# A change to a kernel

A Trainium2 kernel in raw Bass. Each change is traced through the code before it is run; then its result is given, and at the end why.

## The inputs

From the reference program:

~~~python
D_MODEL = 2048
BATCH = 1
SEQ = 512
DEPTH = 2
CHUNK = 64
HEAD_DIM = 64
D_MIX = D_MODEL
A_HEADS = (D_MIX // 2) // HEAD_DIM
A_WIDTH = A_HEADS * HEAD_DIM
A_LEFT_CHUNKS = 8
A_BAND = (A_LEFT_CHUNKS + 1) * CHUNK
MAX_REL_DIST = 128
B_HEADS = (D_MIX - A_WIDTH) // HEAD_DIM
B_WIDTH = B_HEADS * HEAD_DIM
B_KV_HEADS = max(1, B_HEADS // 8)
B_KV_WIDTH = B_KV_HEADS * HEAD_DIM
B_WINDOW = 128
B_BAND_CHUNKS = max(1, B_WINDOW // CHUNK)
B_BAND = B_BAND_CHUNKS * CHUNK
ROPE_THETA = 10000.0
EPS = 1e-6
NEG = -1e30
COL_SIZES = [A_WIDTH, A_WIDTH, A_WIDTH, A_WIDTH, B_WIDTH, B_KV_WIDTH, B_KV_WIDTH, B_WIDTH]
D_IN = sum(COL_SIZES)
SPLITS = [int(v) for v in np.cumsum(COL_SIZES)[:-1]]
kernel_name = "hybrid_chunked_relbias_swa_sink_gated"
_drawn_inputs = setup_inputs
def setup_inputs(seed: int = 0) -> dict:
    key = jax.random.key(seed)
    ks = jax.random.split(key, 8)
    x = jax.random.normal(ks[0], (BATCH, SEQ, D_MODEL), jnp.float32)
    norm_g = 1.0 + 0.02 * jax.random.normal(ks[1], (DEPTH, D_MODEL), jnp.float32)
    w_in = jax.random.normal(ks[2], (DEPTH, D_MODEL, D_IN), jnp.float32) * (D_MODEL ** -0.5)
    a_rel_bias = 0.1 * jax.random.normal(ks[3], (DEPTH, A_HEADS, 2 * MAX_REL_DIST + 1), jnp.float32)
    b_sinks = 0.5 * jax.random.normal(ks[4], (DEPTH, B_HEADS), jnp.float32)
    w_out = jax.random.normal(ks[5], (DEPTH, D_MIX, D_MODEL), jnp.float32) * (D_MIX ** -0.5)
    final_norm_g = 1.0 + 0.02 * jax.random.normal(ks[6], (D_MODEL,), jnp.float32)
    return {"x": x, "norm_g": norm_g, "w_in": w_in, "a_rel_bias": a_rel_bias,
            "b_sinks": b_sinks, "w_out": w_out, "final_norm_g": final_norm_g}
def setup_inputs(seed=0):
    import zlib
    import numpy as np
    out = dict(_drawn_inputs(seed))
    spreads = {}
    factors = {'norm_g': 8.0, 'a_rel_bias': 8.0, 'b_sinks': 8.0, 'final_norm_g': 2.79}
    for name, (base, spread) in spreads.items():
        noise = np.random.default_rng([zlib.crc32(name.encode()), seed]).standard_normal(out[name].shape)
        drawn = base * np.exp(spread * noise) if base else spread * noise
        out[name] = __import__('jax').numpy.asarray(drawn.astype(out[name].dtype))
    for name, factor in factors.items():
        out[name] = (out[name] * factor).astype(out[name].dtype)
    return out
~~~

## The kernel

This version passes the check below. Parts that the changes do not touch are left out, as marked.

~~~python
from contextlib import ExitStack
import numpy as np
import concourse.bass as bass
from concourse import mybir
F32 = mybir.dt.float32
F32R = mybir.dt.float32r
ALU = mybir.AluOpType
ACT = mybir.ActivationFunctionType
P = 128
SEQ = 512
D_MODEL = 2048
DEPTH = 2
HEAD_DIM = 64
CHUNK = 64
A_WIDTH = 1024
B_WIDTH = 1024
KV_WIDTH = 128
REL = 257
EPS = 1e-6
ROPE_THETA = 10000.0
SCALE = HEAD_DIM ** -0.5
NEG = -1e30
LOWEST = 3.0e38
KT = D_MODEL // P
QT = SEQ // P
PAIRS = A_WIDTH // P
PTS = 4
KC = KT // PTS
A_SLOTS = 4 * PAIRS
IN_TILES = (4 * A_WIDTH + 2 * B_WIDTH + 2 * KV_WIDTH) // P
OUT_TILES = D_MODEL // P
TILES = IN_TILES + OUT_TILES
W_PAD = 2
E_A = 8
E_B = 4
E_LAYER = PAIRS * (E_A + E_B)
V_LAYER = PAIRS + 1
ROPES = PAIRS + 1
ROWS_LAYER = 2 * (PAIRS - 1) * (PTS - 1)
PV_A = (6, 11)
PV_B = (5, 7)
TURN_A = tuple(range(2, 2 + E_A))
TURN_B = (2, 3, 5, 6)
N_SET = 7
X_TILES = (2, 2, 4, 4, 4)
X_FIRST = tuple(sum(X_TILES[:c]) for c in range(len(X_TILES)))
OUT_KS = (range(0, 3), range(3, 6), range(6, 10), range(10, KT - 1))
POOL_OUT = [2, 5, 8, 11, 14]
VECTOR_OUT = [k for k in range(KT) if k not in POOL_OUT]
EXT = 640
PT_STEP = 384
PT_B = 896
PT_COLS = 2 * PT_B
N_CONST = 5
def trunk(nc, xT, w, rb, sinks, gains, cos, sin, eye, flip, ext, xs, out):
    with ExitStack() as ctx:
        def sb(name, shape, dt=F32):
            return ctx.enter_context(nc.sbuf_tensor(name, shape, dt))
        def bank(name):
            return ctx.enter_context(nc.psum_tensor(name, [P, SEQ], F32))
        def sem(name):
            return ctx.enter_context(nc.semaphore(name))
        act_hi = sb("act_hi", [P, KT, SEQ], F32R)
        act_lo = sb("act_lo", [P, KT, SEQ], F32R)
        xy = sb("xy", [P, KT, SEQ])
        w_raw = sb("w_raw", [P, 2, KT * P])
        w_hi = sb("w_hi", [P, 2, KT * P], F32R)
# ... lines 68 to 76 left out
        temp = sb("temp", [P, 7, SEQ])
        rstd = sb("rstd", [P, SEQ])
        r_cols = sb("r_cols", [P, QT])
        cos_sb = sb("cos_sb", [P, SEQ])
        sin_sb = sb("sin_sb", [P, SEQ])
        eye_sb = sb("eye_sb", [P, P])
        flip_sb = sb("flip_sb", [P, P])
        ones_sb = sb("ones_sb", [P, P])
        mask_b = sb("mask_b", [P, 192])
        gain_sb = sb("gain_sb", [P, (DEPTH + 1) * KT])
# ... lines 87 to 101 left out
        acc = [t_graw, t_gate]
        ext_sb = temp[0:2 * PAIRS * DEPTH, 0:2, :].rearrange("p a b -> p (a b)")[:, 0:EXT]
        a_v = v_st[:, 0:1024].rearrange("p (t c) -> p t c", t=QT)
        b_v = v_st[:, :].rearrange("p (g t c) -> p g t c", g=2, t=QT)
        ps_proj = [bank("ps_proj0"), bank("ps_proj1")]
        ps_s = [bank("ps_s0"), bank("ps_s1")]
        ps_t = [bank("ps_t0"), bank("ps_t1")]
        ps_o = [bank("ps_o0"), bank("ps_o1")]
        const_in = sem("const_in")
# ... lines 111 to 118 left out
        x_ready = sem("x_ready")
        x_stored = sem("x_stored")
        h_hi_done = sem("h_hi_done")
        h_lo_done = sem("h_lo_done")
        w_hi_done = sem("w_hi_done")
        w_lo_done = sem("w_lo_done")
        proj_done = sem("proj_done")
        rows_done = sem("rows_done")
        part_done = sem("part_done")
        proj_free = sem("proj_free")
        sq_done = sem("sq_done")
        sq_even_done = sem("sq_even_done")
        nsink_set = sem("nsink_set")
        acc_done = [sem("acc_done0"), sem("acc_done1")]
        ms_done = sem("ms_done")
        sqrt_done = sem("sqrt_done")
        root_done = sem("root_done")
        spread_done = sem("spread_done")
        rstd_done = sem("rstd_done")
        last_rstd_done = sem("last_rstd_done")
        tanh_done = sem("tanh_done")
        gate_done = sem("gate_done")
        q_hi_done = sem("q_hi_done")
        q_done = sem("q_done")
        k_hi_done = sem("k_hi_done")
        k_done = sem("k_done")
        swapped = sem("swapped")
        rope_cos = sem("rope_cos")
        rope_done = sem("rope_done")
        v_turned = sem("v_turned")
        v_hi_done = sem("v_hi_done")
        v_done = sem("v_done")
        strips_in = sem("strips_in")
        s_done = sem("s_done")
        biased = sem("biased")
        exp_done = sem("exp_done")
        den_done = sem("den_done")
        rden_done = sem("rden_done")
        normed = sem("normed")
        turned = sem("turned")
        pt_hi_done = sem("pt_hi_done")
        pt_done = sem("pt_done")
        o_done = sem("o_done")
        o_half = sem("o_half")
        o_sum = sem("o_sum")
        y_done = sem("y_done")
        y_hi_done = sem("y_hi_done")
        y_lo_done = [sem("y_lo_done0"), sem("y_lo_done1")]
        res_in = [sem("res_in0"), sem("res_in1")]
        pads_zero = sem("pads_zero")
        sink_copied = sem("sink_copied")
        out_made = [sem("out_made0"), sem("out_made1")]
        gained = sem("gained")
        carried = sem("carried")
        out_stored = sem("out_stored")
        xT_v = xT.rearrange("(k p) s -> p k s", p=P)
        xs_v = xs.rearrange("(k p) s -> k p s", p=P)
        w_v = w.rearrange("n p c -> (n p) c")
        block = ctx.enter_context(nc.Block())
        def tile0(L):
            return L * TILES
        def pair_a(L, a):
            return L * (2 * PAIRS) + a
        def pair_b(L, b):
            return L * (2 * PAIRS) + b + PAIRS
        def step_a(L, a):
            return L * E_LAYER + a * E_A
        def step_b(L, b):
            return L * E_LAYER + b * E_B + PAIRS * E_A
        def chunk(c):
            return slice(c * KC * P, (c + 1) * KC * P)
        def att_a(L, a):
            return "a", pair_a(L, a), L * V_LAYER + a, step_a(L, a), 0
        def att_b(L, b, kv):
            return "b", pair_b(L, b), L * V_LAYER + PAIRS, step_b(L, b), kv
        def xy_tile(j):
            if isinstance(j, int):
                return xy[:, j, :]
            return xy[:, bass.ds(j, 1), :].rearrange("p o s -> p (o s)")
        def turned_views(kind, pt, ps, e):
            if kind == "a":
                i = e % QT
                first = pt[:, i * P:(i + 1) * P]
                dst = bass.AP(tensor=first.tensor, offset=first.offset,
                              ap=[list(first.ap[0]), [PT_STEP, i + 1], [1, P]])
                return dst, ps[:, 0:(i + 1) * P].rearrange("p (k c) -> p k c", c=P)
            first = e // 2 * PT_B
            if e % 2 == 0:
                return pt[:, first:first + 384], ps[:, 0:384]
            return pt[:, first + 384:first + PT_B], ps[:, :]
        def sq_odd(j):
            return sq[1] if j % 4 == 3 else probs[:, 0, :]
        def carry_wait(eng):
            eng.sem_inc(carried, 1)
        @block.sync
        def _(sp):
            def prefetch(T, s):
                sp.wait_ge(w_lo_done, T * PTS + (s + 1) * PTS)
                sp.dma_start(w_raw[:, s % 2, :], w_v[bass.ds(T * P + (s + 2) * P, P), :]).then_inc(w_in[s % 2], 16)
            def load_strips(L, a):
                pair = ext[bass.ds((L * PAIRS + a) * 2, 2), :]
                top = bass.AP(tensor=pair.tensor, offset=pair.offset, ap=[[1, 64], [EXT, 2], [1, SEQ]])
                end = bass.AP(tensor=pair.tensor, offset=pair.offset + 64, ap=[[1, 64], [EXT, 2], [1, SEQ - CHUNK]])
                sp.dma_start(strips[0:64, :, :], top).then_inc(strips_in, 16)
                sp.dma_start(strips[64:P, :, 0:SEQ - CHUNK], end).then_inc(strips_in, 16)
            def load_residual(L, j, par):
                sp.dma_start(res[par], xs[bass.ds(L * (KT * P) + j * P, P), :]).then_inc(res_in[par], 16)
            def store_x(L, j):
                with sp.If(L < DEPTH - 1):
                    sp.wait_ge(x_ready, L * KT + (j + (KT + 1)))
                    sp.dma_start(xs[bass.ds(L * (KT * P) + (j + KT) * P, P), :], xy_tile(j)).then_inc(x_stored, 16)
            sp.dma_start(w_raw[:, 0, chunk(0)], w[0][:, chunk(0)]).then_inc(w_first[0], 16)
            sp.dma_start(gain_sb[:, :], gains).then_inc(gains_in, 16)
            for c, (k, n) in enumerate(zip(X_FIRST, X_TILES)):
                sp.dma_start(xy[:, k:k + n, :], xT_v[:, k:k + n, :]).then_inc(x_in[c], 16)
                if c + 1 < PTS:
                    sp.dma_start(w_raw[:, 0, chunk(c + 1)], w[0][:, chunk(c + 1)]).then_inc(w_first[c + 1], 16)
# ... lines 236 to 242 left out
            sp.dma_start(psink[:, :], sink_rows).then_inc(const_in, 16)
            for dst, src in ((cos_sb, cos), (sin_sb, sin), (eye_sb, eye), (flip_sb, flip)):
                sp.dma_start(dst[:, :], src).then_inc(const_in, 16)
            with sp.Fori(0, DEPTH) as L:
                T = tile0(L)
                for s in range(2):
                    prefetch(T, s)
                with sp.If(L < 1):
                    sp.dma_start(xs[0:D_MODEL, :], xT).then_inc(x_stored, 16)
                for s in range(2, 4):
                    prefetch(T, s)
# ... lines 254 to 261 left out
                with sp.Fori(1, PAIRS) as u:
                    for s in range(2):
                        prefetch(T + (u * 2 + (A_SLOTS + 2)), s)
                sp.wait_ge(q_done, pair_b(L, PAIRS))
                sp.wait_ge(x_stored, L * (16 * OUT_TILES) + 16)
                for s in range(2):
                    load_residual(L, s, s)
                for s in range(2):
                    prefetch(T + IN_TILES, s)
                with sp.Fori(1, OUT_TILES // 2) as o:
                    for s in range(2):
                        sp.wait_ge(x_ready, L * KT + (o * 2 + (s + KT - 1)))
                        load_residual(L, o * 2 + s, s)
                        store_x(L, o * 2 + (s - 2))
                        prefetch(T + (o * 2 + IN_TILES), s)
                for s in range(2):
                    store_x(L, OUT_TILES - 2 + s)
            for k in range(KT):
                if k in POOL_OUT:
                    sp.wait_ge(out_made[1], POOL_OUT.index(k) + 1)
                else:
                    sp.wait_ge(out_made[0], VECTOR_OUT.index(k) + 1)
                sp.dma_start(out[k * P:(k + 1) * P, :], xy[:, k, :]).then_inc(out_stored, 16)
            sp.wait_ge(out_stored, 16 * KT)
            sp.wait_ge(x_stored, 16 + (DEPTH - 1) * 16 * OUT_TILES)
        @block.tensor
        def _(pe):
            def product(dst, n, k, start, stop):
                wh = w_hi[:, n % 2, k * P:(k + 1) * P]
                wl = w_lo[:, n % 2, k * P:(k + 1) * P]
                pe.matmul(dst, wh, act_hi[:, k, :], start=start, stop=False)
                pe.matmul(dst, wh, act_lo[:, k, :], start=False, stop=False)
                return pe.matmul(dst, wl, act_hi[:, k, :], start=False, stop=stop)
            def project(T, s, pt, ks=None, ready=None, ps=None, count=False):
                ps = ps_proj[s % 2] if ps is None else ps
                ks = range(pt * KC, (pt + 1) * KC) if ks is None else ks
                for k in ks:
                    if k % KC == 0 or k == ks[0]:
                        pe.wait_ge(w_lo_done, T * PTS + (s * PTS + k // KC + 1))
                    if ready is not None:
                        ready(k)
                    last = k == KT - 1
                    mm = product(ps[:, :], s, k, k == 0, last)
                    if last:
                        mm.then_inc(proj_done, 1)
                if count:
                    mm.then_inc(rows_done, 1)
            def wait_bank(T, s):
                pe.wait_ge(proj_free, T + (s - 1))
            def turn_v(v):
                pe.wait_ge(proj_free, v)
                for t in range(QT):
                    mm = pe.transpose(ps_o[0][:, t * P:(t + 1) * P], t_v[:, t * P:(t + 1) * P], eye_sb[:, :])
                mm.then_inc(v_turned, 1)
            def scores_a(g, v, e0, e):
                h, i = divmod(e, QT)
                if e == 0:
                    pe.wait_ge(q_done, g + 1)
                    pe.wait_ge(k_done, v + 1)
                if e >= 2:
                    pe.wait_ge(biased, e0 + (e - 1))
                n = (i + 1) * P
                dst = ps_s[e % 2][:, 0:n]
                qs = q_st[:, h, i * P:(i + 1) * P]
                pe.matmul(dst, qs, k_hi2[:, h, 0:n], start=True, stop=False)
                pe.matmul(dst, qs, k_lo2[:, h, 0:n], start=False, stop=True).then_inc(s_done, 1)
            def turn_a(e0, e):
                i = e % QT
                pe.wait_ge(normed, e0 + (e + 1))
                if e >= 2:
                    pe.wait_ge(pt_done, e0 + (e - 1))
                for kt in range(i + 1):
                    mm = pe.transpose(ps_t[e % 2][:, kt * P:(kt + 1) * P], probs[:, e % 2, kt * P:(kt + 1) * P],
                                      flip_sb[:, :])
                mm.then_inc(turned, 1)
            def values_a(v, e0, h):
                if h == 0:
                    pe.wait_ge(v_done, v + 1)
                pe.wait_ge(pt_done, e0 + (h + 1) * QT)
                for kt in range(QT):
                    for part in (pt_hi, pt_lo):
                        mm = pe.matmul(ps_o[h][:, kt * P:SEQ], a_v[:, kt, h * P:(h + 1) * P],
                                       part[:, kt * (PT_STEP + P):kt * PT_STEP + SEQ],
                                       start=(kt == 0 and part is pt_hi), stop=(kt == QT - 1 and part is pt_lo))
                mm.then_inc(o_done, 1)
            def scores_b(g, v, e0, e, kv):
                h, j = divmod(e, 2)
# ... lines 349 to 353 left out
                for i in (2 * j, 2 * j + 1):
# ... lines 355 to 359 left out
                    mm = pe.matmul(dst, qs, k_lo2[:, kv, keys], start=False, stop=True)
                mm.then_inc(s_done, 1)
            def turn_b(e0, e):
                j = e % 2
# ... lines 364 to 367 left out
                for i in (2 * j, 2 * j + 1):
                    for half in range(2):
# ... lines 370 to 373 left out
                        c += P
                mm.then_inc(turned, 1)
            def values_b(v, e0, h, kv):
                if h == 0:
                    pe.wait_ge(v_done, v + 1)
                pe.wait_ge(pt_done, e0 + (h + 1) * 2)
                for kt in range(QT):
                    n = min(256, SEQ - kt * P)
                    for part in (pt_hi, pt_lo):
                        mm = pe.matmul(ps_o[h][:, kt * P:kt * P + n], b_v[:, kv, kt, h * 64:h * 64 + P],
                                       part[:, h * PT_B + kt * 256:h * PT_B + kt * 256 + n], start=(kt == 0 and part is pt_hi),
                                       stop=(kt == QT - 1 and part is pt_lo), skip_group_check=True)
                mm.then_inc(o_done, 1)
            def attend(att, p):
                if att is None:
                    return
                kind, g, v, e0, kv = att
                if kind == "a":
                    if p in PV_A:
                        values_a(v, e0, PV_A.index(p))
                    if p in TURN_A:
                        turn_a(e0, TURN_A.index(p))
                    if p < E_A:
                        scores_a(g, v, e0, p)
                else:
                    if p in TURN_B:
                        turn_b(e0, TURN_B.index(p))
                    if p in PV_B:
                        values_b(v, e0, PV_B.index(p), kv)
                    if p < E_B:
                        scores_b(g, v, e0, p, kv)
            def unit(T, slots, att, last_is_v):
                for s in range(slots):
                    wait_bank(T, s)
                    for pt in range(PTS):
                        p = s * PTS + pt
                        attend(att, p)
                        if last_is_v and p == 1:
                            turn_v(T)
                        project(T, s, pt, count=slots == 2 and s == 1 and pt < PTS - 1)
            def mean_square(L):
                for src, ready, count in ((acc[1], acc_done[1], L * (KT // 2 - 1) + (KT // 2 - 1)),
                                          (acc[0], acc_done[0], L * (KT // 2) + KT // 2),
                                          (sq[1], sq_done, L * KT + KT)):
                    pe.wait_ge(ready, count)
                    for t in range(QT):
                        mm = pe.matmul(ps_s[0][:, t:t + 1], src[:, t * P:(t + 1) * P], ones_sb[:, 0:1],
                                       start=src is acc[1] and t == 0, stop=src is sq[1] and t == QT - 1,
                                       skip_group_check=True)
                mm.then_inc(ms_done, 1)
            def spread(L, ps):
                pe.wait_ge(root_done, L + 1)
                for t in range(QT):
                    mm = pe.matmul(ps[:, t * P:(t + 1) * P], r_cols[:, t:t + 1].to_broadcast([P, P]), eye_sb[:, :],
                                   start=True, stop=True)
                mm.then_inc(spread_done, 1)
            pe.sem_inc(proj_done, 1)
            pe.sem_inc(rows_done, PTS - 1)
            pe.wait_ge(const_set, N_SET)
            with pe.Fori(0, DEPTH) as L:
                T = tile0(L)
                for s in range(4):
                    if s == 3:
                        wait_bank(T, s)
                    for pt in range(PTS):
                        if s == 2 and pt == 1:
                            spread(L, ps_s[1])
                        project(T, s, pt, ready=(lambda k: pe.wait_ge(h_lo_done, L * KT + (k + 1))) if s == 0 else None,
                                ps=ps_o[0] if s == 2 else None)
                    if s == 1:
                        mean_square(L)
                        pe.wait_ge(const_in, 16 * N_CONST)
                with pe.Fori(1, PAIRS) as u:
                    unit(T + u * 4, 4, att_a(L, u - 1), True)
                unit(T + A_SLOTS, 4, att_a(L, PAIRS - 1), True)
                unit(T + (A_SLOTS + 4), 2, att_b(L, 0, 0), True)
                with pe.Fori(2, PAIRS // 2 + 1) as u:
                    unit(T + (u * 2 + (A_SLOTS + 2)), 2, att_b(L, u - 1, 0), False)
                with pe.Fori(PAIRS // 2 + 1, PAIRS) as u:
                    unit(T + (u * 2 + (A_SLOTS + 2)), 2, att_b(L, u - 1, 1), False)
                O = T + IN_TILES
                last_att = att_b(L, PAIRS - 1, 1)
                def y_ready(k):
                    pe.wait_ge(y_lo_done[k % 2], L * (KT // 2) + (k // 2 + 1))
                wait_bank(O, 0)
# ... lines 459 to 461 left out
                for pt in range(PTS):
                    attend(last_att, pt)
                    for k, part in passes[pt * n:(pt + 1) * n]:
# ... lines 465 to 468 left out
                        if part == "lo":
                            y_ready(k)
                        mm = pe.matmul(ps_proj[0][:, :], (w_lo if part == "lo of w" else w_hi)[:, 0, k * P:(k + 1) * P],
                                       (act_lo if part == "lo" else act_hi)[:, k, :],
                                       start=k == 0 and part == "hi", stop=False)
                mm.then_inc(part_done, 1)
                wait_bank(O, 1)
                for pt in range(PTS):
                    attend(last_att, PTS + pt)
                    project(O, 1, pt, ks=OUT_KS[pt])
                for s in range(2):
                    project(O, s, PTS - 1, ks=[KT - 1], ready=y_ready if s == 0 else None)
                with pe.Fori(1, OUT_TILES // 2) as o:
                    for s in range(2):
                        pe.wait_ge(x_ready, L * KT + (o * 2 + (KT + s - 1)))
                        for pt in range(PTS):
                            project(O + o * 2, s, pt, count=s == 1 and pt < PTS - 1)
            mean_square(DEPTH)
            spread(DEPTH, ps_s[1])
            spread(DEPTH, ps_t[0])
        @block.scalar
        def _(act):
            def copy(dst, src, scale=1.0):
                return nc.scalar.activation(dst, src, ACT.Copy, scale=scale)
            def split_w(T, s, c, part=None):
                if c == 0:
                    act.wait_ge(w_in[s % 2], T * 8 + ((s - s % 2) * 8 + 16))
                if part is not None and c == 0:
                    act.wait_ge(part_done, part + 1)
                if c == (0 if part is None else PTS - 1):
                    act.wait_ge(proj_done, T + s)
                copy(w_hi[:, s % 2, chunk(c)], w_raw[:, s % 2, chunk(c)]).then_inc(w_hi_done, 1)
            def hi_v_a(v):
                act.wait_ge(v_turned, v + 1)
                copy(v_st[:, 0:1024].rearrange("p (t r c) -> p t r c", t=QT, c=64)[:, :, 0::3, :],
                     ps_o[0][:, :].rearrange("p (t r c) -> p t r c", t=QT, c=64)).then_inc(v_hi_done, 1)
            def hi_v_b(v):
                act.wait_ge(v_turned, v + 1)
                for kv in range(2):
                    src = ps_o[0][:, :].rearrange("p (t r c) -> p t r c", t=QT, c=64)[:, :, kv, :]
                    copy(b_v[:, kv, :, 0:64], src)
                    last = copy(b_v[:, kv, :, 128:192], src)
                last.then_inc(v_hi_done, 1)
            def hi_q(src_ready, g, reverse):
                src_ready()
                for h in range(2):
                    rows = slice(64 * h, 64 * h + 64)
                    dst = q_st[rows, h, :].rearrange("p (t c) -> p t c", t=QT)
                    src = t_q[rows, :].rearrange("p (t c) -> p t c", t=QT)
                    last = copy(dst, src[:, :, ::-1] if reverse else src, scale=SCALE)
                last.then_inc(q_hi_done, 1)
            def hi_k(src_ready):
                src_ready()
                for h in range(2):
                    for half in range(2):
                        last = copy(k_hi2[64 * half:64 * half + 64, h, :], t_k[64 * h:64 * h + 64, :])
                last.then_inc(k_hi_done, 1)
            def hi_p(kind, g, e0, e):
                if kind == "a" and e == QT:
                    act.wait_ge(o_done, g * 2 + 1)
                act.wait_ge(turned, e0 + (e + 1))
                dst, src = turned_views(kind, pt_hi[:, :], ps_t[e % 2], e)
                copy(dst, src).then_inc(pt_hi_done, 1)
            def softmax_a(e0, e, other):
                n = (e % QT + 1) * P
                row = probs[:, e % 2, 0:n]
                act.wait_ge(biased, e0 + (e + 1))
                nc.scalar.activation(row, row, ACT.Exp, bias=nmax[:, e % 2, 0:1], scale=-1.0,
                                     accum_out=psum_e[:, e % 2, 0:1]).then_inc(exp_done, 1)
                other()
                act.wait_ge(rden_done, e0 + (e + 1))
                copy(row, row, scale=rden[:, e % 2, 0:1]).then_inc(normed, 1)
            def softmax_b(e0, e, other):
                h, j = divmod(e, 2)
# ... lines 543 to 554 left out
            def half_out(g, h):
                act.wait_ge(o_done, g * 2 + (h + 1))
                copy(t_ot[64 * h:64 * h + 64, :], ps_o[h][64 - 64 * h:128 - 64 * h, :]).then_inc(o_half, 1)
            def gate(T, s, g):
                act.wait_ge(proj_free, T + (s + 1))
                nc.scalar.activation(t_gate, t_graw, ACT.Tanh).then_inc(tanh_done, 1)
            def attend(att, p, other=lambda: None):
                kind, g, v, e0, kv = att
                steps, turn, pv = (E_A, TURN_A, PV_A) if kind == "a" else (E_B, TURN_B, PV_B)
                if p in turn:
                    hi_p(kind, g, e0, turn.index(p))
                if p in pv:
                    half_out(g, pv.index(p))
                if p < steps:
                    (softmax_a if kind == "a" else softmax_b)(e0, p, other)
                else:
                    other()
            def square(L, j, half, par):
                act.wait_ge(x_ready, L * KT + (j + 1))
                act.wait_ge(acc_done[par], L * (KT // 2 - par) + half)
                nc.scalar.activation(sq[par], xy_tile(j), ACT.Square).then_inc(sq_done, 1)
# ... lines 576 to 604 left out
            def load_table(column):
                copy(scrap[:, column:column + 1], eps_sb[:, :])
            def root(L):
                act.wait_ge(ms_done, L + 1)
                nc.scalar.activation(r_cols[:, :], ps_s[0][:, 0:QT], ACT.Sqrt, scale=1.0 / D_MODEL,
                                     bias=eps_sb[:, 0:1]).then_inc(sqrt_done, 1)
# ... lines 611 to 613 left out
            act.wait_ge(w_first[0], 16)
            copy(w_hi[:, 0, chunk(0)], w_raw[:, 0, chunk(0)]).then_inc(w_hi_done, 1)
            with act.Fori(0, DEPTH) as L:
                T = tile0(L)
                load_table(1)
                for k in range(KT):
                    if k > 0 and k % KC == 0:
                        with act.If(L < 1):
                            act.wait_ge(w_first[k // KC], 16)
                            copy(w_hi[:, 0, chunk(k // KC)], w_raw[:, 0, chunk(k // KC)]).then_inc(w_hi_done, 1)
                    if k % KC == 0 and k // KC < PTS - 1:
                        act.wait_ge(rows_done, L * ROWS_LAYER + (k // KC + 1))
# ... lines 626 to 628 left out
                    nc.scalar.activation(act_hi[:, k, :], xy[:, k, :], ACT.Copy,
                                         scale=gain_sb[:, bass.ds(L * KT + k, 1)]).then_inc(h_hi_done, 1)
                for s in range(4):
                    for pt in range(PTS):
# ... lines 633 to 637 left out
                    if s == 0:
                        with act.If(L > 0):
                            square(L, KT - 1, KT // 2 - 1, 1)
                        with act.If(L < 1):
                            for j in range(1, KT, 2):
                                if j >= 5:
                                    act.wait_ge(acc_done[1], j // 2 - 1)
                                nc.scalar.activation(sq_odd(j), xy[:, j, :], ACT.Square).then_inc(sq_done, 2)
                with act.Fori(1, PAIRS) as u:
                    unit(T + u * 4, L, 4, att_a(L, u - 1), "va", ("a", pair_a(L, u), None))
# ... lines 648 to 655 left out
                O = T + IN_TILES
                att = att_b(L, PAIRS - 1, 1)
                def hi_y(k):
                    if k % KC == 0 and k // KC < PTS - 1:
                        act.wait_ge(rows_done, L * ROWS_LAYER + (ROWS_LAYER // 2 + k // KC + 1))
                    if k == KT - KC:
                        act.wait_ge(proj_done, O + 1)
                    if k in (0, KT - 2, KT - 1):
                        act.wait_ge(y_done, pair_b(L, PAIRS - 1) + {0: -1, KT - 2: 0, KT - 1: 1}[k])
                    copy(act_hi[:, k, :], xy[:, k, :]).then_inc(y_hi_done, 1)
                def hi_ys(first, last):
                    for k in range(first, last):
                        hi_y(k)
# ... lines 669 to 671 left out
                    def other():
                        hi_ys(*{0: (8, 10), 1: (13, 15)}.get(p, (0, 0)))
                        if 1 < p < PTS:
                            split_w(O, 1, p - 1)
                        if p > PTS:
                            split_w(O, 2, p - PTS - 1, L)
                    attend(att, p, other)
                    if p == 0:
                        hi_ys(10, 13)
                    if p == 1:
                        split_w(O, 1, 0)
                        gate(O, -1, att[1])
                    if p == PTS - 1:
                        split_w(O, 1, PTS - 1)
                hi_y(KT - 1)
                split_w(O, 2, PTS - 1, L)
                square(L + 1, 0, 0, 0)
                with act.Fori(1, OUT_TILES // 2) as o:
                    for s in range(2):
                        for pt in range(PTS):
                            split_w(O + o * 2, s + 1, pt)
                            if pt == 0:
                                square(L + 1, o * 2 + (s - 1), o + (s - 1), 1 - s)
            for k in POOL_OUT:
                nc.scalar.activation(xy[:, k, :], xy[:, k, :], ACT.Copy,
                                     scale=gain_sb[:, DEPTH * KT + k:DEPTH * KT + k + 1]).then_inc(gained, 1)
            square(DEPTH, OUT_TILES - 1, OUT_TILES // 2 - 1, 1)
            root(DEPTH)
            act.wait_ge(spread_done, DEPTH + 2)
            copy(rstd[:, :], ps_t[0][:, :]).then_inc(last_rstd_done, 1)
        @block.vector
        def _(dve):
            def low(dst, src, hi, scale=None):
                if scale is None:
                    return nc.vector.tensor_tensor(dst, src, hi, ALU.subtract)
                return nc.vector.scalar_tensor_tensor(out=dst, in0=src, scalar=scale, in1=hi, op0=ALU.mult,
                                                      op1=ALU.subtract)
            def split_w(T, s, c):
                dve.wait_ge(w_hi_done, T * PTS + (s * PTS + c + 1))
                low(w_lo[:, s % 2, chunk(c)], w_raw[:, s % 2, chunk(c)],
                    w_hi[:, s % 2, chunk(c)].bitcast(F32)).then_inc(w_lo_done, 1)
            def take(T, s, dst, scale=1.0, ps=None):
                dve.wait_ge(proj_done, T + (s + 2))
                nc.vector.scalar_tensor_tensor(out=dst, in0=(ps or ps_proj[s % 2])[:, :], scalar=scale, in1=rstd[:, :],
                                               op0=ALU.mult, op1=ALU.mult).then_inc(proj_free, 1)
            def swap(T, s, src):
                dve.wait_ge(proj_free, T + (s + 1))
                for r in range(4):
                    last = nc.vector.tensor_copy(t_sw[32 * r:32 * r + 32, :], src[32 * (r ^ 1):32 * (r ^ 1) + 32, :])
                last.then_inc(swapped, 1)
            def lo_q(g, reverse):
                dve.wait_ge(q_hi_done, g + 1)
                for h in range(2):
                    own, other = slice(64 * h, 64 * h + 64), slice(64 - 64 * h, 128 - 64 * h)
                    dst = q_st[other, h, :].rearrange("p (t c) -> p t c", t=QT)
                    hi = q_st[own, h, :].bitcast(F32).rearrange("p (t c) -> p t c", t=QT)
                    src = t_q[own, :].rearrange("p (t c) -> p t c", t=QT)
                    last = low(dst, src[:, :, ::-1] if reverse else src, hi, SCALE)
                last.then_inc(q_done, 1)
            def lo_k(v):
                dve.wait_ge(k_hi_done, v + 1)
                for h in range(2):
                    own = slice(64 * h, 64 * h + 64)
                    for half in range(2):
                        last = low(k_lo2[64 * half:64 * half + 64, h, :], t_k[own, :], k_hi2[own, h, :].bitcast(F32))
                last.then_inc(k_done, 1)
            def lo_v_a(v):
                dve.wait_ge(v_hi_done, v + 1)
                low(a_v[:, :, 64:192].rearrange("p t (r c) -> p t r c", r=2),
                    ps_o[0][:, :].rearrange("p (t r c) -> p t r c", t=QT, r=2),
                    v_st[:, 0:1024].bitcast(F32).rearrange("p (t r c) -> p t r c", t=QT, c=64)[:, :, 0::3, :]
                    ).then_inc(v_done, 1)
            def lo_v_b(v):
                dve.wait_ge(v_hi_done, v + 1)
                for kv in range(2):
                    last = low(b_v[:, kv, :, 64:128],
                               ps_o[0][:, :].rearrange("p (t r c) -> p t r c", t=QT, c=64)[:, :, kv, :],
                               v_st[:, :].bitcast(F32).rearrange("p (g t c) -> p g t c", g=2, t=QT)[:, kv, :, 0:64])
                last.then_inc(v_done, 1)
            def bias_a(v, i0, e0, e):
                n = (e % QT + 1) * P
                if e == 0:
                    dve.wait_ge(strips_in, i0 * 32 + 32)
                dve.wait_ge(s_done, e0 + (e + 1))
                carry_wait(dve)
                nc.vector.tensor_tensor_reduce(
                    out=probs[:, e % 2, 0:n], in0=ps_s[e % 2][:, 0:n], in1=strips[:, e // QT, SEQ - n:SEQ],
                    scale=-1.0, scalar=LOWEST, op0=ALU.add, op1=ALU.min,
                    accum_out=nmax[:, e % 2, 0:1]).then_inc(biased, 1)
            def bias_b(e0, e):
                h, j = divmod(e, 2)
                dve.wait_ge(s_done, e0 + (e + 1))
                carry_wait(dve)
                for t in range(2):
                    c0 = P if 2 * j + t == 0 else CHUNK
                    cols = slice(t * 256 + c0, t * 256 + 256)
                    last = nc.vector.tensor_tensor_reduce(
                        out=probs[:, e % 2, cols], in0=ps_s[e % 2][:, cols], in1=mask_b[:, c0 - CHUNK:192],
                        scale=-1.0, scalar=nsink_now[:, h:h + 1], op0=ALU.add, op1=ALU.min,
                        accum_out=nmax[:, e % 2, t:t + 1])
                last.then_inc(biased, 1)
            def invert(kind, e0, e, b_steps):
                dve.wait_ge(exp_done, e0 + (e + 1))
                if kind == "a":
                    nc.vector.reciprocal(rden[:, e % 2, 0:1], psum_e[:, e % 2, 0:1]).then_inc(rden_done, 1)
                else:
                    nc.vector.tensor_tensor(denom[:, e % 2, :], psum_e[:, e % 2, :], sink_e[:, e % 2, :],
                                            ALU.add).then_inc(den_done, 1)
                    dve.wait_ge(den_done, b_steps + (e + 1))
                    nc.vector.reciprocal(rden[:, e % 2, :], denom[:, e % 2, :]).then_inc(rden_done, 1)
            def lo_p(kind, e0, e):
                dve.wait_ge(pt_hi_done, e0 + (e + 1))
                dst, src = turned_views(kind, pt_lo[:, :], ps_t[e % 2], e)
                hi, _ = turned_views(kind, pt_hi[:, :].bitcast(F32), ps_t[e % 2], e)
                low(dst, src, hi).then_inc(pt_done, 1)
            def sum_halves(g, h, tile):
                dve.wait_ge(o_half, g * 2 + (h + 1))
                rows = slice(64 * h, 64 * h + 64)
                nc.vector.tensor_tensor(xy_rows(rows, tile), ps_o[h][rows, :], t_ot[rows, :],
                                        ALU.add).then_inc(o_sum, 1)
            def xy_rows(rows, j):
                if isinstance(j, int):
                    return xy[rows, j, :]
                return xy[rows, bass.ds(j, 1), :].rearrange("p o s -> p (o s)")
            def gated(g, tile):
                dve.wait_ge(o_sum, g * 2 + 2)
                dve.wait_ge(gate_done, g + 1)
                nc.vector.tensor_tensor(xy_tile(tile), xy_tile(tile), t_gate, ALU.mult).then_inc(y_done, 1)
            def gate(g):
                dve.wait_ge(tanh_done, g + 1)
                nc.vector.scalar_tensor_tensor(out=t_gate, in0=t_gate, scalar=1.0, in1=t_graw, op0=ALU.add,
                                               op1=ALU.mult).then_inc(gate_done, 1)
            def take_sinks(L, b):
                col = (L * PAIRS + b) * 2
                nc.vector.tensor_copy(nsink_now[:, :], nsink[:, bass.ds(col, 2)]).then_inc(sink_copied, 1)
                nc.vector.tensor_copy(psink_now[:, :], psink[:, bass.ds(col, 2)]).then_inc(sink_copied, 1)
                dve.wait_ge(sink_copied, col + 2)
# ... lines 809 to 884 left out
            def residual(L, j, half, par, n):
                dve.wait_ge(proj_done, n + 2)
                dve.wait_ge(res_in[par], (L * (OUT_TILES // 2) + half) * 16 + 16)
                nc.vector.tensor_tensor(xy_tile(j), ps_proj[par][:, :], res[par], ALU.add
                                        ).then_inc(x_ready, 1)
                dve.wait_ge(x_ready, L * KT + (KT + 1 + j))
                dve.sem_inc(proj_free, 1)
            def last_residual(L):
                dve.wait_ge(proj_done, tile0(L) + 1)
                dve.wait_ge(res_in[1], L * (OUT_TILES // 2 * 16))
                nc.vector.tensor_tensor(xy[:, KT - 1, :], ps_proj[1][:, :], res[1], ALU.add).then_inc(x_ready, 1)
                dve.wait_ge(x_ready, L * KT + KT)
                dve.sem_inc(proj_free, 1)
            def sum_odd(L, j, half, src=sq[1]):
                dve.wait_ge(sq_done, L * KT + (j + 1))
                if isinstance(half, int) and half == 0:
                    nc.vector.tensor_copy(acc[1], src).then_inc(acc_done[1], 1)
                else:
                    dve.wait_ge(acc_done[1], L * (KT // 2 - 1) + half)
                    nc.vector.tensor_tensor(acc[1], acc[1], src, ALU.add).then_inc(acc_done[1], 1)
            def invert_root(L):
                dve.wait_ge(sqrt_done, L + 1)
                nc.vector.reciprocal(r_cols[:, :], r_cols[:, :]).then_inc(root_done, 1)
            def take_rstd(L):
                dve.wait_ge(spread_done, L + 1)
                nc.vector.tensor_copy(rstd[:, :], ps_s[1][:, :]).then_inc(rstd_done, 1)
                dve.wait_ge(rstd_done, L + 1)
            nc.vector.memset(ones_sb[:, :], 1.0).then_inc(const_set, 1)
# ... lines 913 to 918 left out
            with dve.Fori(0, DEPTH) as L:
                T = tile0(L)
                for k in range(KT):
# ... lines 922 to 928 left out
                    low(act_lo[:, k, :], xy[:, k, :], act_hi[:, k, :].bitcast(F32),
                        gain_sb[:, bass.ds(L * KT + k, 1)]).then_inc(h_lo_done, 1)
                for s in range(4):
                    for pt in range(PTS):
# ... lines 933 to 939 left out
                    if s == 0:
                        with dve.If(L < 1):
# ... lines 942 to 945 left out
                            dve.wait_ge(const_in, 16 * N_CONST)
                            nc.vector.tensor_scalar(nsink[:, :], psink[:, :], -1.0, None, ALU.mult).then_inc(nsink_set, 1)
                            dve.wait_ge(nsink_set, 1)
                            for j in range(1, KT - 2, 2):
# ... lines 950 to 965 left out
                O = T + IN_TILES
                att = att_b(L, PAIRS - 1, 1)
                def lo_y(k):
                    if k % 2:
                        dve.wait_ge(y_hi_done, L * KT + (k + 1))
                        low(act_lo[:, k, :], xy[:, k, :], act_hi[:, k, :].bitcast(F32)).then_inc(y_lo_done[1], 1)
                for p in range(2 * PTS):
                    def other():
                        for k in {0: (1, 3), 1: (5, 7, 9), 2: (11, 13)}.get(p, ()):
                            lo_y(k)
                        if 1 < p < PTS:
                            split_w(O, 1, p - 1)
                        if p > PTS:
                            split_w(O, 2, p - PTS - 1)
# ... lines 980 to 990 left out
                split_w(O, 2, PTS - 1)
                for first in (True, False):
                    def body(o):
                        for s in range(2):
                            for pt in range(PTS):
                                if pt == 0:
                                    residual(L, o * 2 + (s - 1), o + (s - 1), 1 - s, O + (o * 2 + (s - 1)))
                                split_w(O + o * 2, s + 1, pt)
                                if pt == 1 and s == 0:
                                    sum_odd(L + 1, o * 2 - 1, o - 1)
                    if first:
                        body(1)
                    else:
                        with dve.Fori(2, OUT_TILES // 2) as o:
                            body(o)
            last_residual(DEPTH)
            invert_root(DEPTH)
            dve.wait_ge(spread_done, DEPTH + 1)
            for k in VECTOR_OUT:
                nc.vector.scalar_tensor_tensor(out=xy[:, k, :], in0=xy[:, k, :],
                                               scalar=gain_sb[:, DEPTH * KT + k:DEPTH * KT + k + 1], in1=ps_s[1][:, :],
                                               op0=ALU.mult, op1=ALU.mult).then_inc(out_made[0], 1)
        @block.gpsimd
        def _(pool):
            def sum_even(L, j, half):
                pool.wait_ge(sq_done, L * KT + (j + 1))
                if isinstance(half, int) and half == 0:
                    carry_wait(pool)
                    nc.gpsimd.tensor_copy(acc[0], sq[0]).then_inc(acc_done[0], 1)
                else:
                    pool.wait_ge(acc_done[0], L * (KT // 2) + half)
                    nc.gpsimd.tensor_tensor(acc[0], acc[0], sq[0], ALU.add).then_inc(acc_done[0], 1)
            def rope(n, src, r):
                pool.wait_ge(proj_free, n + 1)
                nc.gpsimd.tensor_tensor(t_cos, src, cos_sb[:, :], ALU.mult).then_inc(rope_cos, 1)
                pool.wait_ge(swapped, r + 1)
                nc.gpsimd.tensor_tensor(t_sw, t_sw, sin_sb[:, :], ALU.mult).then_inc(rope_cos, 1)
                pool.wait_ge(rope_cos, r * 2 + 2)
                nc.gpsimd.tensor_tensor(src, t_cos, t_sw, ALU.add).then_inc(rope_done, 1)
            for j in range(0, KT, 2):
                if j in X_FIRST:
                    pool.wait_ge(x_in[X_FIRST.index(j)], 16)
                dst = acc[0] if j == 0 else sq[0]
                if j >= 4:
                    pool.wait_ge(acc_done[0], j // 2)
                last = nc.gpsimd.tensor_tensor(dst, xy[:, j, :], xy[:, j, :], ALU.mult)
                if j == 0:
                    last.then_inc(acc_done[0], 1)
                else:
                    last.then_inc(sq_even_done, 1)
                    pool.wait_ge(sq_even_done, j // 2)
                    pool.wait_ge(acc_done[0], j // 2)
                    nc.gpsimd.tensor_tensor(acc[0], acc[0], sq[0], ALU.add).then_inc(acc_done[0], 1)
            pool.wait_ge(ext_made, 1)
            pool.dma_start(ext, ext_sb[:, :]).then_inc(ext_out, 16)
            pool.wait_ge(const_in, 16 * N_CONST)
            with pool.Fori(0, DEPTH) as L:
                B = tile0(L) + A_SLOTS
                rope(B + 1, t_q, L * ROPES)
                rope(B + 2, t_k, L * ROPES + 1)
                pool.wait_ge(turned, step_b(L, 0))
                carry_wait(pool)
                for c in (0, 256):
                    last = nc.gpsimd.memset(probs[:, :, c:c + CHUNK], 0.0)
                last.then_inc(pads_zero, 1)
                with pool.Fori(1, PAIRS) as b:
                    rope(B + (b * 2 + 2), t_q, L * ROPES + (b + 1))
                for k in range(0, KT, 2):
                    pool.wait_ge(y_hi_done, L * KT + (k + 1))
                    nc.gpsimd.tensor_tensor(act_lo[:, k, :], xy[:, k, :], act_hi[:, k, :].bitcast(F32),
                                            ALU.subtract).then_inc(y_lo_done[0], 1)
                sum_even(L + 1, 0, 0)
                with pool.Fori(1, OUT_TILES // 2) as o:
                    sum_even(L + 1, o * 2, o)
            pool.wait_ge(last_rstd_done, 1)
            for i, k in enumerate(POOL_OUT):
                pool.wait_ge(gained, i + 1)
                nc.gpsimd.tensor_tensor(xy[:, k, :], xy[:, k, :], rstd[:, :], ALU.mult).then_inc(out_made[1], 1)
def tables():
    f32 = np.float32
    inv = f32(1.0) / (f32(ROPE_THETA) ** (np.arange(0, HEAD_DIM, 2, dtype=f32) / f32(HEAD_DIM)))
    ang = np.arange(SEQ, dtype=f32)[None, :] * inv[:, None]
    c, s = np.cos(ang).astype(f32), np.sin(ang).astype(f32)
    return np.concatenate([c, c, c, c]), np.concatenate([-s, s, -s, s])
def tile_columns():
    aq, ak, av, ag = 0, A_WIDTH, 2 * A_WIDTH, 3 * A_WIDTH
    bq = 4 * A_WIDTH
    bk = bq + B_WIDTH
    bv = bk + KV_WIDTH
    bg = bv + KV_WIDTH
    cols = []
    for u in range(PAIRS):
        cols += [base + u * P for base in (ag, aq, ak, av)]
    cols += [bg, bq, bk, bv]
    for u in range(1, PAIRS):
        cols += [bq + u * P, bg + u * P]
    return cols
def kernel(**inputs):
    import concourse.bacc as bacc
    from concourse.bass_utils import run_bass_kernel_spmd
    x, w_in, w_out = inputs["x"], inputs["w_in"], inputs["w_out"]
    w = np.zeros((DEPTH * TILES + W_PAD, P, KT * P), w_in.dtype)
    for layer in range(DEPTH):
        for n in range(TILES):
            src = (w_in[layer][:, tile_columns()[n]:tile_columns()[n] + P] if n < IN_TILES
                   else w_out[layer][:, (n - IN_TILES) * P:(n - IN_TILES + 1) * P])
            w[layer * TILES + n] = np.asarray(src).reshape(KT, P, P).transpose(1, 0, 2).reshape(P, KT * P)
    gains = np.concatenate([np.asarray(inputs["norm_g"]), np.asarray(inputs["final_norm_g"])[None]])
# ... lines 1099 to 1111 left out
    args = [nc.dram_tensor(name, a.shape, mybir.dt.from_np(a.dtype), kind="ExternalInput").ap()
            for name, a in arrays.items()]
    ext = nc.dram_tensor("ext", (DEPTH * 2 * PAIRS, EXT), F32, kind="Internal").ap()
    xs = nc.dram_tensor("xs", ((DEPTH + 1) * D_MODEL, SEQ), F32, kind="Internal").ap()
    out = nc.dram_tensor("out", (D_MODEL, SEQ), F32, kind="ExternalOutput").ap()
# ... lines 1117 to 1120 left out
~~~

## The check

Each version is built for the chip and then run in the instruction-level simulator with its race detector on. The run must end, and the outputs must be finite and agree with the reference within bounds. A version can fail by a data race, a semaphore race, a deadlock, NaN or inf, wrong values, a read of memory that it has not written, or a refusal by the build. The simulator fills memory that was never written with NaN and refuses most reads of bytes that still belong to an earlier tile.

## Change 1, to the kernel above

~~~diff
--- before.py
+++ after.py
@@ -45,7 +45,7 @@
 X_TILES = (2, 2, 4, 4, 4)
 X_FIRST = tuple(sum(X_TILES[:c]) for c in range(len(X_TILES)))
 OUT_KS = (range(0, 3), range(3, 6), range(6, 10), range(10, KT - 1))
-POOL_OUT = [2, 5, 8, 11, 14]
+POOL_OUT = [3, 7, 11, 15]
 VECTOR_OUT = [k for k in range(KT) if k not in POOL_OUT]
 EXT = 640
 PT_STEP = 384
~~~

### Trace

1. The diff has one hunk, `POOL_OUT = [3, 7, 11, 15]` in place of `[2, 5, 8, 11, 14]`.
   - `VECTOR_OUT` is derived and becomes 0, 1, 2, 4, 5, 6, 8, 9, 10, 12, 13, 14 (12 entries).
   - Touched: `xy` tiles in the closing code, semaphores `gained`, `out_made[0]`, `out_made[1]`, columns of `gain_sb`, reads of `rstd` and `ps_s[1]`. No shape, bank or allocation changes.

2. Do the counts still meet? ScalarE raises `gained` four times. GpSimd waits `i + 1`, that is 1 to 4, and raises `out_made[1]` four times. The store loop waits `POOL_OUT.index(k) + 1`, at most 4. VectorE raises `out_made[0]` 12 times, and the last store of that set, k = 14, waits for 12. `out_stored` still reaches 16 * 16. No wait is left without its increments, so the counting closes.

3. Operand legality: GpSimd runs `tensor_tensor(xy[:, k, :], xy[:, k, :], rstd[:, :], ALU.mult)`, all SBUF. VectorE reads `ps_s[1]` as its only PSUM tensor. The gain column for k = 15 is DEPTH * KT + 15 = 47, the last of 48 columns in `gain_sb`. All legal.

4. Who writes the final `xy` tiles? The output loop calls `residual(L, o * 2 + (s - 1), ...)`. For o = 1, s = 0 that is tile 1; for o = 4, s = 1 tile 8; for o = 7, s = 1 tile 14. Tile 15 is not reached inside the last layer. It is written after the DVE loop by `last_residual(DEPTH)`: `nc.vector.tensor_tensor(xy[:, KT - 1, :], ps_proj[1][:, :], res[1], ALU.add).then_inc(x_ready, 1)`.

5. What has ScalarE waited for on reaching `for k in POOL_OUT`? With L = 1 its last loop trip, o = 7, runs `square(L + 1, 13, ...)` then `square(L + 1, 14, ...)`. The latter waits `x_ready >= 2 * 16 + 15 = 47`. By `dve.wait_ge(x_ready, L * KT + (KT + 1 + j))` the count is 47 after tile 14 and 48 after `last_residual`. So 47 covers tiles 0 to 14, hence tiles 3, 7 and 11, and also the old list's 14.

6. Is tile 15 covered some other way? The next ScalarE line is `nc.scalar.activation(xy[:, k, :], xy[:, k, :], ACT.Copy, ...)` with k = 15, with no wait in front. The wait for 48 sits in `square(DEPTH, OUT_TILES - 1, OUT_TILES // 2 - 1, 1)`, which comes after that loop.
   - Other waits in the same trip: `split_w(O + 14, 2, 0)` waits `proj_done >= O + 16`. PE raises `proj_done` once before the loop, so this means the projection of tile O + 14 is done, not that of O + 15.
   - `last_residual` itself waits `proj_done >= tile0(DEPTH) + 1`, which is O + 17. That is one more.
   - `gained` is raised by ScalarE and awaited by GpSimd only; VectorE never waits for it before `last_residual`.

   Therefore the ScalarE read and write of `xy[:, 15, :]` and the VectorE write of the same bytes are ordered by nothing. The engines are independent and synchronise only through semaphores, as the Trainium skill's architecture page states.

7. What follows in values? On the likely timing ScalarE reaches tile 15 early, scales the old gated output, and `last_residual` then overwrites it without the gain. If VectorE came first, `square` would take the already scaled tile into the mean square. Either order spoils the result, but the unordered pair comes before any output comparison.

8. Remaining places, GpSimd on tiles 3, 7 and 11: `pool.wait_ge(gained, i + 1)` follows the ScalarE write, and `pool.wait_ge(last_rstd_done, 1)` covers `rstd`. VectorE on tiles 2, 5, 8 and 14: those are its own `residual` writes with their `x_ready` waits. ScalarE's squares of those tiles raise `sq_done`, which feeds the mean square, `ms_done`, `sqrt_done`, `root_done` and `spread_done` before VectorE overwrites them. These close.

9. Left out are part of `attend`, `unit` and the duties of the middle loops; none lies between ScalarE's last loop trip and its tile-15 copy. The forecast is a data race between ScalarE's in-place gain copy of `xy[:, 15, :]` and VectorE's `last_residual`. It is present on every schedule, and wrong values rank behind it.

Verdict before the run: it fails with a data race (chance of passing: 2 in 100).

### Result

The version failed with a data race.

~~~text
RaceCondition: Single-core race (core 0)
WRITE(xy) without proper synchronization with prior op WRITE(xy) which is Activation instruction #1668, but this WRITE is only synchronized with Activation instructions through #1664.
Prior Instruction I-3784 : ACT Activation out=[dt.float32@xy_set+7680:[[8192, 128], [1, 512]]] in=[dt.float32@xy_set+7680:[[8192, 128], [1, 512]], 0, dt.float32@gain_sb_set+47:[[48, 128], [1, 1]], 0] func=ActivationFunctionType.Copy  update:S[gained]++1
Current Instruction I-5389 : DVE TensorTensor wait:S[res_in1]>=256 out=[dt.float32@xy_set+7680:[[8192, 128], [1, 512]]] in=[dt.float32@ps_proj1_set:[[512, 128], [1, 512]], dt.float32@temp_set+512:[[3584, 128], [1, 512]]] op=AluOpType.add  update:S[x_ready]++1
~~~

## Trying a fix

Step 6 found this fault. Offset 7680 is 15 * 512, tile 15; gain column 47 is its gain. The DVE line is `last_residual`, waiting `res_in1` for 256. Activation #1668 updates `gained`, beyond #1664. Step 7's square-before-gain requirement makes moving `square(DEPTH, ...)` preferable to adding a wait.

~~~diff
--- before.py
+++ after.py
@@ -693,8 +693,8 @@
                             if pt == 0:
                                 square(L + 1, o * 2 + (s - 1), o + (s - 1), 1 - s)
+            square(DEPTH, OUT_TILES - 1, OUT_TILES // 2 - 1, 1)
             for k in POOL_OUT:
                 nc.scalar.activation(xy[:, k, :], xy[:, k, :], ACT.Copy,
                                      scale=gain_sb[:, DEPTH * KT + k:DEPTH * KT + k + 1]).then_inc(gained, 1)
-            square(DEPTH, OUT_TILES - 1, OUT_TILES // 2 - 1, 1)
             root(DEPTH)
             act.wait_ge(spread_done, DEPTH + 2)
~~~

The moved `square` waits for `x_ready` 48, so every gain copy follows `last_residual`, and tile 15 is squared before its gain. Its other wait, `acc_done[1]` at 21, depends on VectorE sums that do not need `gained`, so no cycle arises and no count changes. A same-engine hazard between the square's read and the in-place copy is a small risk: the passing version had tile 14 in a similar position. Chance of passing: 95 in 100.

The patched version passed the check.

The run confirms that the patch cures the reported race and that the outputs agree with the reference; it was not run on a chip. The new `POOL_OUT` stays whole. Given up is the overlap of the gain copies of tiles 3, 7 and 11 with `last_residual`: they needed only the count of 47, and now follow the wait for 48. The printed code shows no other place to mend.

## Why change 1 failed

The deciding rule is the one on the Trainium skill's architecture page: engines are ordered only by semaphores. Before the change the list ended at tile 14, and `square(L + 1, 14, ...)` with its wait for 47 stood ahead of the copies. A chip would be harmed (not run): an early copy is overwritten by an unscaled tile, and a late one feeds a scaled tile into `square`.

The trace in hindsight. The forecast was right. Steps 4 to 6 decided it, and they hold: within the last layer's closing code tile 15 is written by `last_residual`, ScalarE holds 47 when the copy needs 48, and `gained` is awaited by GpSimd alone.

The message settles step 6's unordered pair. The order guessed in step 7, ScalarE first, agrees with the message, which lists the copy as prior. Wrong values, ranked second, were not seen on their own, since the run stopped at the race. The patched version removes both: tile 15 is finished, then squared, then scaled. Step 9's unseen lines carried no weight.

To carry over. When a change alters which tiles a loop handles in place, check for each new index that the waits already passed there cover that tile's last producer, and that every use of the old value comes before the in-place write. The final tile may be written by separate code after the loop and awaited only further down.
